# Modulated, gated two-branch block with an S5 scan and layer norms

A Trainium2 kernel in Tile, and a series of changes to it. Each change is traced through the code, then its result is given.

The prologue loads `x` into `xn[s][h]`, eight column blocks by two token halves. It normalizes each block on the vector engine with the `lnw` statistics, transposes 128-column groups on the tensor engine and lets `modulate` write the split pair `xT[h][k]`. The unit loop then calls `pro_main` three times per unit, accumulating in the six PSUM banks `vb[b][h]`, while `matvec` and `mods` produce the modulation terms `ss[:, s]` from the streamed `ada` tiles. `xn` and `xT` share the sixteen slots of each tag `slot0` and `slot1`, and weight chunks pass through `wraw` into `whi` and `wlo`. Later phases run projections, the S5 scan and the output products. The kernel writes no semaphores: recorded reads and writes of each tile order the engines.

## The inputs

The reference program's inputs, by name, type and shape:

~~~text
x: float32 [1, 1024, 2048]
c: float32 [1, 2048]
ctx: float32 [1, 256, 2048]
c_ctx: float32 [2048]
w_ada: float32 [1, 2048, 6144]
b_ada: float32 [1, 6144]
w_in: float32 [1, 2048, 5120]
sgu_ln_g: float32 [1, 1024]
sgu_ln_b: float32 [1, 1024]
w_spatial: float32 [1, 8, 128, 128]
b_spatial: float32 [1, 8, 128]
s5_lam_re: float32 [1, 2, 64, 64]
s5_lam_im: float32 [1, 2, 64, 64]
s5_log_step: float32 [1, 2, 64]
s5_b_re: float32 [1, 2, 64, 64, 16]
s5_b_im: float32 [1, 2, 64, 64, 16]
s5_c_re: float32 [1, 2, 64, 16, 64]
s5_c_im: float32 [1, 2, 64, 16, 64]
s5_d: float32 [1, 1024]
w_glu: float32 [1, 1024, 1024]
b_glu: float32 [1, 1024]
w_out: float32 [1, 2048, 2048]
ln_g: float32 [1, 2048]
ln_b: float32 [1, 2048]
~~~

## The kernel

This version passes the check below. Parts that the changes do not touch are left out, as marked.

~~~python
import math
from contextlib import ExitStack
import numpy as np
import concourse.bass as bass
import concourse.tile as tile
from concourse import mybir
from concourse.masks import make_identity
FT = mybir.dt.float32
FR = mybir.dt.float32r
I32 = mybir.dt.int32
AF = mybir.ActivationFunctionType
OP = mybir.AluOpType
AX = mybir.AxisListType
G = 64
GU = 2
NU = (G + GU - 1) // GU
F = 53
KC, KL = 32, 128
NK = KC + KL
def dap(t, offset, ap):
    return bass.AP(tensor=t.tensor, offset=t.offset + offset, ap=[list(a) for a in ap])
def split_consts(v, bits):
    c1 = np.float32(math.floor(v * 2 ** bits) / 2 ** bits)
    r = v - float(c1)
    e = math.floor(math.log2(r))
    c2 = np.float32(math.floor(r * 2 ** (bits - e)) / 2 ** (bits - e)) if r else np.float32(0)
    c3 = np.float32(r - float(c2))
    return float(c1), float(c2), float(c3)
class S5:
    def __init__(self, nc, ins, dram, ident):
        self.nc, self.ins, self.d, self.ident = nc, ins, dram, ident
    def params(self, pool):
        t = pool.tile([128, 3, 64], FT, name="lam")
        for i, n in enumerate(("lam_re", "lam_im", "lstep")):
            self.nc.sync.dma_start(t[:, i], self.ins[n])
        self.lam = t[:, 0], t[:, 1], t[:, 2]
    def cmul(self, eng, o_re, o_im, a_re, a_im, b_re, b_im, t1, t2):
        eng.tensor_mul(t1, a_re, b_re)
        eng.tensor_mul(t2, a_im, b_im)
        eng.tensor_sub(o_re, t1, t2)
        eng.tensor_mul(t1, a_re, b_im)
        eng.tensor_mul(t2, a_im, b_re)
        eng.tensor_add(o_im, t1, t2)
    def exp_parts(self, s, x):
        nc, v = self.nc, self.nc.vector
        M = float(np.float32(1.5 * 2 ** 23))
# ... lines 47 to 59 left out
    def tables(self, pool, psum):
# ... lines 61 to 63 left out
        def s(name, dt=FT, shape=(128, 64)):
            return pool.tile(list(shape), dt, name="t_" + name)
        lr, li, ls = self.lam
        tab = pool.tile([128, G, F], FT, name="tab")
# ... lines 68 to 76 left out
        M = float(np.float32(1.5 * 2 ** 23))
# ... lines 78 to 100 left out
        pr = pool.tile([128, 9, 64], FT, name="pr")
        pi = pool.tile([128, 9, 64], FT, name="pi")
        t1 = pool.tile([128, 10, 64], FT, name="t1")
        t2 = pool.tile([128, 10, 64], FT, name="t2")
# ... lines 105 to 135 left out
        def square(r, i):
            v.tensor_mul(a, r, i)
            v.scalar_tensor_tensor(b, i, -2.0, i, op0=OP.mult, op1=OP.mult)
            v.tensor_scalar(r, b, 1.0, None, op0=OP.add)
            v.tensor_scalar(i, a, 2.0, None, op0=OP.mult)
        def unit(r, i):
            v.tensor_mul(a, r, r)
            v.tensor_mul(b, i, i)
            v.tensor_add(a, a, b)
            v.tensor_scalar(a, a, -0.5, 1.5, op0=OP.mult, op1=OP.add)
            v.tensor_mul(r, r, a)
            v.tensor_mul(i, i, a)
# ... lines 148 to 173 left out
        for h in range(2):
            gs = slice(32 * h, 32 * h + 32)
            bt = pool.tile([128, 32, 2, 16], FT, name="bt", tag="scr", bufs=2)
# ... lines 177 to 183 left out
        yr, yi = (pool.tile([128, 16, 64], FT, name=x, tag="scr", bufs=2) for x in ("yr", "yi"))
# ... lines 185 to 218 left out
        w = [pool.tile([128, 16, 64], FT, name=x, tag="scr", bufs=2) for x in ("qr", "qi")]
# ... lines 220 to 242 left out
    def setup(self, pool, psum):
# ... lines 244 to 246 left out
        for i in range(2):
            b = pool.tile([128, GU, 2, 34], FT, name=f"bblk{i}", bufs=1)
            nc.vector.memset(b, 0.0)
            self.bb.append(b)
        self.eye = pool.tile([128, 16], FT, name="eye", bufs=1)
        nc.sync.dma_start(self.eye, self.ins["eye"])
        self.dsk = pool.tile([128, NU], FT, name="dsk", bufs=1)
        nc.sync.dma_start(self.dsk, self.ins["dsk"])
        self.st = {}
    def t(self, shape, name, bufs=None):
        return self.pool.tile(shape, FT, name=name, bufs=bufs)
# ... lines 258 to 274 left out
    def load_u(self, u):
        nc, d = self.nc, self.d
        z = self.st[u]
        g0, n = z["g0"], z["n"]
        z["u"] = self.t([128, GU, NK], "uu")
        nc.sync.dma_start(z["u"][:, :n], dap(d["ub"], g0 * 128 * NK, [[NK, 128], [128 * NK, n], [1, NK]]))
    def make_t(self, u):
# ... lines 282 to 287 left out
        P = [z["tab"][:, :n, 10 * k:10 * k + 10].unsqueeze(3).to_broadcast([128, n, 10, 16]) for k in range(2)]
        C = [z["c"][:, :n, k][:, :, None].to_broadcast([128, n, 10, 16]) for k in range(2)]
# ... lines 290 to 299 left out
    def make_e(self, u):
# ... lines 301 to 306 left out
        X = [z["rot"][:, :n, 26 * k:10 + 26 * k].unsqueeze(3).to_broadcast([128, n, 10, 16]) for k in range(2)]
        Y = [z["rot"][:, :n, 10 + 26 * k:26 + 26 * k][:, :, None].to_broadcast([128, n, 10, 16]) for k in range(2)]
# ... lines 309 to 329 left out
    def pe_z(self, u):
        nc = self.nc
        z = self.st[u]
        ps = z["zps"] = self.psum([128, 512])
        b = z["bblk"]
        for k, T in enumerate((z["tr"], z["ti"])):
            for q in range(GU):
                for h in range(2):
                    nc.tensor.matmul(ps[64 * q + 32 * h:64 * q + 32 * h + 32, 0:72], b[:, q, k, 1:33],
                                     T[:, q].rearrange("p i c -> p (i c)")[:, 72 * h:72 * h + 72],
                                     start=(k == 0), stop=(k == 1 and h == 1), skip_group_check=True)
        for k, T in enumerate((z["tr"], z["ti"])):
            for q in range(GU):
                nc.tensor.matmul(ps[64 * q:64 * q + 32, 0:16], b[64:128, q, k, 0:32], T[64:128, q, 9],
                                 start=False, stop=(k == 1), skip_group_check=True)
    def evac_z(self, u):
        nc, d = self.nc, self.d
        z = self.st[u]
        zs = self.t([128, 72], "zs")
        ps = z["zps"]
        nc.vector.scalar_tensor_tensor(zs[:, 0:16], self.eye, self.dsk[:, u:u + 1], ps[:, 0:16],
                                       op0=OP.mult, op1=OP.add)
        nc.scalar.activation(zs[:, 16:72], ps[:, 16:72], AF.Copy)
        for q in range(GU):
            nc.scalar.dma_start(dap(d["z5"], (z["g0"] + q) * 32 * 144, [[72, 2], [144, 32], [1, 72]]),
                                zs[64 * q:64 * q + 64])
    def load_k(self, u):
        nc, d = self.nc, self.d
        z = self.st[u]
        n, g0 = z["n"], z["g0"]
        z["k"] = self.t([128, GU, 128], "uk")
        for g in range(n):
            nc.sync.dma_start(z["k"][:, g], dap(d["z5"], (g0 + g) * 32 * 144 + 32, [[16, 8], [288, 16], [1, 128]]))
    def pe_b(self, u):
        nc = self.nc
        z = self.st[u]
        n = z["n"]
        z["b"] = [self.psum([128, GU, NK]) for _ in range(2)]
        for g in range(n):
            for k, w in enumerate((z["wr"], z["wi"])):
                nc.tensor.matmul(z["b"][k][:, g], w[:, g], z["u"][:, g], start=True, stop=True)
    def rot(self, u):
# ... lines 372 to 374 left out
        P = z["p"] = [self.t([128, GU, NK], f"p{k}", 1) for k in range(4)]
# ... lines 376 to 384 left out
    def scan(self, u):
# ... lines 386 to 388 left out
        P = z["p"]
# ... lines 390 to 398 left out
    def back(self, u):
# ... lines 400 to 402 left out
        P = z["p"]
# ... lines 404 to 414 left out
    def pe_y(self, u):
        nc = self.nc
        z = self.st[u]
        n = z["n"]
        y = z["y"] = self.psum([128, GU, 128])
        for g in range(n):
            nc.tensor.matmul(y[:, g], z["k"][:, g], z["u"][:, g, KC:NK], start=True, stop=False)
            for T, S in ((z["tr"], z["sr"]), (z["ti"], z["si"])):
                nc.tensor.matmul(y[:, g], T[:, g, 1:9].rearrange("p i c -> p (i c)"), S[:, g], start=False,
                                 stop=T is z["ti"])
    def evac_y(self, u):
        nc, d = self.nc, self.d
        z = self.st.pop(u)
        n, g0 = z["n"], z["g0"]
        ys = self.t([128, GU, 128], "ys")
        nc.scalar.activation(ys[:, :n], z["y"][:, :n], AF.Gelu)
        for g in range(n):
            nc.scalar.dma_start(dap(d["y5"], (g0 + g) * 16384, [[128, 8], [1024, 16], [1, 128]]), ys[:, g])
def s5_host(i):
    C = np.ascontiguousarray
    def dp(a):
        return C(a[0].transpose(0, 2, 1).reshape(128, G))
    o = {}
    o["lam_re"], o["lam_im"] = dp(i["s5_lam_re"]), dp(i["s5_lam_im"])
    o["lstep"] = C(np.broadcast_to(i["s5_log_step"][0][:, None, :], (2, 64, G)).reshape(128, G))
    b = np.stack([i["s5_b_re"][0], i["s5_b_im"][0]])
    o["b_dp"] = C(b.transpose(1, 3, 2, 0, 4).reshape(128, G, 2, 16))
# ... lines 442 to 451 left out
    o["dsk"], o["eye"] = d2, e2
    return o
D = 2048
SEQ, CTX = 1024, 256
ALPHA = float(2.0 ** 0.25)
EPS = 1e-6
class Meter:
    def __init__(self, clock, name, engine):
        self._c, self._n, self._e = clock, name, engine
    def __getattr__(self, op):
        f = getattr(self._e, op)
        if op == "dma_start" or not callable(f):
            return f
        def g(*args, **kw):
            r = f(*args, **kw)
            out = args[0] if args else kw["out"]
            n = 1
            for d in out.shape[1:]:
                n *= d
            c = self._c
            if self._n == "pe":
                src = args[2] if len(args) > 2 and op == "matmul" else args[1]
                rate = 0.42 if src.dtype == FR else (1.7 if op == "matmul" else 0.85)
                c.pe += max(n, 64) * rate * (0.5 if out.shape[0] < 64 else 1.0)
            elif self._n == "dve":
                c.dve = max(c.dve, c.pe) + (n + 130) / 0.96
            elif self._n == "pool":
                c.pool = max(c.pool, c.pe) + n * 2.2 + 160
            else:
                c.act = max(c.act, c.pe) + n * 0.85 + 220
            return r
        return g
class Clock:
    pe = dve = pool = act = 0.0
class Metered:
    def __init__(self, nc):
        self.clock = c = Clock()
        self._nc = nc
        self.vector, self.scalar = Meter(c, "dve", nc.vector), Meter(c, "act", nc.scalar)
        self.tensor, self.gpsimd, self.sync = Meter(c, "pe", nc.tensor), Meter(c, "pool", nc.gpsimd), nc.sync
    def __getattr__(self, n):
        return getattr(self._nc, n)
class Weights:
    def __init__(self, nc, pool, chunks):
        self.nc, self.pool, self.chunks = nc, pool, chunks
        self.raw, self.hl, self.cuts = {}, {}, {}
        self.nl = self.ns = 0
    def load_to(self, i):
        while self.nl <= min(i, len(self.chunks) - 1):
            t = self.raw[self.nl] = self.alloc_raw(self.nl)
            self.nc.sync.dma_start(t, self.chunks[self.nl])
            self.nl += 1
    def split_to(self, i):
        self.load_to(i)
        while self.ns <= min(i, len(self.chunks) - 1):
            t = self.raw.pop(self.ns)
            hi, lo = self.alloc(self.ns)
            n = t.shape[1] // self.cuts.get(self.ns, 1)
            for c in range(0, t.shape[1], n):
                c = slice(c, c + n)
                self.nc.scalar.activation(hi[:, c], t[:, c], AF.Copy)
                self.nc.vector.tensor_sub(lo[:, c], t[:, c], hi[:, c].bitcast(FT))
            self.hl[self.ns] = (hi, lo)
            self.ns += 1
    def get(self, i):
        self.split_to(i)
        return self.hl.pop(i)
def build(tc, a, out, scratch):
    nc = Metered(tc.nc)
    ck = nc.clock
    V, S, T, P, SP = nc.vector, nc.scalar, nc.tensor, nc.gpsimd, nc.sync
    es = ExitStack()
    consts = es.enter_context(tc.tile_pool(name="consts", bufs=1))
    slots = es.enter_context(tc.tile_pool(name="slots", bufs=16))
    wpool = es.enter_context(tc.tile_pool(name="wpool", bufs=2))
    pp_es = ExitStack()
    pp = pp_es.enter_context(tc.tile_pool(name="pp", bufs=1, space=bass.MemoryType.PSUM))
    es.enter_context(tc.manual_schedule())
    def bank(tag, bufs):
        return pp.tile([128, 512], FT, name=tag, tag=tag, bufs=bufs)
    def slot(dt, name, h):
        return slots.tile([128, 1024], dt, name=name, tag=f"slot{h}", bufs=16)
    def parts(name, h):
        t = slot(FR, name, h)
        return t[:, 0:512], t[:, 512:1024]
    chunks, first = [], {}
    blocks = ([("v", m) for m in range(4)] + [("zb", 0)] + [("ub", m) for m in range(8)]
# ... lines 539 to 541 left out
    def add(key, src):
        first[key] = len(chunks)
        chunks.append(src)
# ... lines 545 to 556 left out
    W = Weights(nc, wpool, chunks)
    def walloc(i):
        if i >= first["out", 1, 7, 0]:
            return [slot(FR, n, 0) for n in ("whi", "wlo")]
        p, n_ = (pro_p, 3) if i in (0, 1, 2, 5) else (wpool, 2)
        return [p.tile([128, 1024], FR, name=n, bufs=n_) for n in ("whi", "wlo")]
    W.alloc = walloc
    W.cuts[6] = 2
    W.alloc_raw = lambda i: wpool.tile([128, 1024], FT, name="wraw", tag="whi" if i == 2 else "wraw")
    def wget(key, held=0):
        i = first[key]
        r = W.get(i)
        W.load_to(i + 2 - held)
        if not held:
            W.split_to(i + 1)
        return r
    tasks = []
    def pump(n=1):
        for _ in range(n):
            for t in list(tasks):
                if next(t, StopIteration) is StopIteration:
                    tasks.remove(t)
    def wait(n):
        for _ in range(n):
            yield
    def until(t):
        while ck.pe < t:
            yield
    def room(ahead=2500):
        while ck.dve > ck.pe + ahead:
            yield
    def start(t):
        if next(t, StopIteration) is not StopIteration:
            tasks.insert(0, t)
    def drain(*ts):
        while any(t in tasks for t in ts) if ts else tasks:
            ck.pe += 1300
            pump()
    io = consts.tile([128, 256], FT, name="io")
# ... lines 596 to 598 left out
    ss = consts.tile([128, 8, 4, 2], FT, name="ss")
    bada = consts.tile([128, 8, 4], FT, name="bada")
    SP.dma_start(bada, a["b_mod"])
    vecs = consts.tile([128, 3, 8], FT, name="vecs")
    SP.dma_start(vecs, a["vecs"])
    cc = consts.tile([128, 2, 16], FT, name="cc")
    SP.dma_start(cc, a["cc"])
    sc = consts.tile([128, 2, 16], FT, name="sc")
    S.activation(sc, cc, AF.Silu)
    stats = consts.tile([128, 8, 8, 6], FT, name="stats")
    lnw = consts.tile([128, 8, 6], FT, name="lnw")
    def rsqrt(var, r, t):
        V.tensor_scalar(var, var, EPS, None, op0=OP.add)
        S.activation(t, var, AF.Sqrt)
        V.reciprocal(r, t)
        V.tensor_mul(t, r, r)
        V.tensor_mul(t, t, var)
        V.tensor_scalar(t, t, -0.5, 1.5, op0=OP.mult, op1=OP.add)
        V.tensor_mul(r, r, t)
    def ln_finish(n0, n1, groups=8):
        for n in range(n0, n1):
            V.bn_aggr(lnw[:, n, 0:2], stats[:, n, :groups])
        rsqrt(lnw[:, n0:n1, 1], lnw[:, n0:n1, 2], lnw[:, n0:n1, 3])
    pro = ExitStack()
    pro_p = pro.enter_context(tc.tile_pool(name="pro", bufs=1))
    cs = pro_p.tile([128, 16, 32], FT, name="cs")
    V.memset(cs, 0.0)
    for m in range(2):
        V.tensor_copy(cs[:, :, m], sc[:, m])
    xn = [[slot(FT, "xn", h).rearrange("p (t c) -> p t c", t=4) for h in range(2)] for _ in range(8)]
    def x_in(h, s0, s1):
        for s in range(s0, s1):
            SP.dma_start(xn[s][h], dap(a["x"], h * 512 * D + s * 256, [[D, 128], [128 * D, 4], [1, 256]]))
    ada = {}
    def ada_load(j):
        if j < 64:
            ada[j] = (wpool.tile([128, 2, 512], FT, name="ada", tag=("whi", "wlo", "wlo")[j - 5]) if 5 <= j < 8 else
                      pro_p.tile([128, 2, 512], FT, name="ada", bufs=5))
            SP.dma_start(ada[j], a["w_mod"][j // 8, j // 2 % 4][:, j % 2 * 2:j % 2 * 2 + 2])
    def norm(s, h, ts=range(4)):
        for t in ts:
            V.tensor_scalar(xn[s][h][:, t], xn[s][h][:, t], lnw[:, 4 * h + t, 0:1], lnw[:, 4 * h + t, 2:3],
                            op0=OP.subtract, op1=OP.mult)
    def x_stats(h, s0, s1):
        for s in range(s0, s1):
            for t in range(4):
                V.bn_stats(stats[:, 4 * h + t, s], xn[s][h][:, t])
    mvb = {}
    def matvec(s, i0, i1):
        for i in range(i0, i1):
            if i == 0:
                mvb[s] = bank("sy", 1)
            n = 8 * s + i
            t = ada.pop(n)
            for j in range(2):
                q = i % 2 * 2 + j
                T.matmul(mvb[s][32 * q:32 * q + 32], cs[:, 2 * i + j], t[:, j], start=(i < 2), stop=(i > 5),
                         skip_group_check=True)
            if not 5 <= n < 8:
                ada_load(n + (8 if n < 5 else 5))
            if i == 7:
                mvs = mvb[s, 1] = pro_p.tile([128, 512], FT, name="mvs")
                S.activation(mvs, mvb[s], AF.Copy)
    def mods(s):
        mvs = mvb[s, 1]
        pt = bank("sy", 1)
        for b in range(4):
            T.transpose(pt[:, b * 128:b * 128 + 128], mvs[:, b * 128:b * 128 + 128], ident)
        red = ss[:, s]
        V.tensor_reduce(red, pt.rearrange("p (b q m) -> p b m q", b=4, q=4)[:, :, 0:2], axis=AX.X, op=OP.add)
        V.tensor_add(red, red, bada[:, s].unsqueeze(2).to_broadcast([128, 4, 2]))
        V.tensor_scalar(ss[:, s, 2:4], ss[:, s, 2:4], 1.0, None, op0=OP.add)
    xT = [{}, {}]
    halves = [slice(0, 512), slice(512, 1024)]
    def turn(k, h, tag="ps"):
        tp = bank(tag, 1)
        for t in range(4):
            T.transpose(tp[:, t * 128:t * 128 + 128], xn[k // 2][h][:, t, (k % 2) * 128:(k % 2) * 128 + 128], ident)
        return tp
    def modulate(k, h, tp):
        sh, sl = ss[:, k // 2, k % 2, 0:1], ss[:, k // 2, 2 + k % 2, 0:1]
        hi, lo = xT[h][k] = parts("xT", h)
        xm = pro_p.tile([128, 512], FT, name="xm")
        S.activation(xm, tp, AF.Identity, bias=sh, scale=sl)
        S.activation(hi, xm, AF.Copy)
        V.tensor_sub(lo, xm, hi.bitcast(FT))
    def kstep(banks, wt, k, st, en):
        for p_, (i, j) in enumerate(((0, 0), (0, 1), (1, 0))):
            for o, x in banks:
                T.matmul(o, wt[i], x[k][j], start=st and p_ == 0, stop=en and p_ == 2,
                         skip_group_check=True)
    def block(key, order=(0, 1), extra=None):
        o = [bank("mm", 4) for _ in range(2)]
        e = bank("ps", 1) if extra else None
        n = 0
        for c in order:
            hi, lo = wget((key, c))
            for kk in range(8):
                k = 8 * c + kk
                wt = (hi[:, kk * 128:kk * 128 + 128], lo[:, kk * 128:kk * 128 + 128])
                bs = list(zip(o, xT))
                if extra:
                    bs.append((e[:, :256], extra))
                kstep(bs, wt, k, n == 0, n == 15)
                n += 1
                pump()
        return o, e
    vb = [[bank(*x) for _ in range(2)] for x in (("mm", 4), ("mm", 4), ("sb", 2))]
    wt0 = {}
    def pro_main(k, h, b):
        c, kk = divmod(k, 8)
        if (b, c) not in wt0:
            wt0[b, c] = W.get(first[("v", b), c])
        hi, lo = wt0[b, c]
        wt = (hi[:, kk * 128:kk * 128 + 128], lo[:, kk * 128:kk * 128 + 128])
        kstep([(vb[b][h], xT[h])], wt, k, k == 0, k == 15)
    units = [(k, h) for h in range(2) for k in range(4)] + [(k, h) for k in range(4, 16) for h in range(2)]
    norms = [(s, h, t) for s in range(2, 8) for h in range(2) if (s > 3 or h) for t in (0, 2)]
    x_in(0, 0, 8)
    for j in range(8):
        ada_load(j)
    raw3 = [W.alloc_raw(b) for b in range(3)]
    for b in range(3):
        W.hl[b] = walloc(b)
    W.nl = W.ns = 3
    def w3_load(c):
        for b in range(3):
            SP.dma_start(raw3[b][:, halves[c]], chunks[b][:, halves[c]])
    def w3_split(b, c):
        hi, lo = (w[:, halves[c]] for w in w3[b])
        S.activation(hi, raw3[b][:, halves[c]], AF.Copy)
        V.tensor_sub(lo, raw3[b][:, halves[c]], hi.bitcast(FT))
    w3 = dict(W.hl)
    w3_load(0)
    x_stats(0, 0, 8)
    ln_finish(0, 4)
    for s in range(4):
        norm(s, 0)
    matvec(0, 0, 8)
    x_in(1, 0, 4)
    tp = turn(*units[0])
    mods(0)
    modulate(*units[0], tp)
    w3_split(0, 0)
    for i, (k, h) in enumerate(units):
        nxt = units[i + 1] if i < 31 else None
        if nxt and i not in (2, 3):
            tp = turn(*nxt)
        if i > 7 and i % 4 == 2 and i < 28:
            matvec(i // 4 + 1, 6, 8)
        pro_main(k, h, 0)
        if nxt and i not in (1, 3):
            modulate(*nxt, tp)
        if i == 0:
            for b in (1, 2):
                w3_split(b, 0)
        if 2 < i < 6:
            w3_split(i - 3, 1)
        if i == 28:
            S.activation(cs[:, 0, 0:1], cs[:, 0, 0:1], AF.Gelu)
        if i == 0:
            matvec(1, 0, 3)
            x_in(1, 4, 8)
            w3_load(1)
        if i == 15:
            W.split_to(5)
            W.load_to(7)
        if i == 31:
            W.split_to(6)
        pro_main(k, h, 1)
        pro_main(k, h, 2)
        if i == 1:
            x_stats(1, 0, 4)
            matvec(1, 3, 8)
            mods(1)
            modulate(*nxt, tp)
            tp = turn(*units[3], "sy")
        if i == 2:
            x_stats(1, 4, 8)
            ln_finish(4, 8)
            norm(0, 1)
        if i == 3:
            matvec(2, 0, 4)
            tp = turn(*nxt)
            modulate(*nxt, tp)
            norm(1, 1)
        if i > 3:
            for s, x, t in norms[:1]:
                norm(s, x, (t, t + 1))
            del norms[:1]
        if i in (4, 5):
            matvec(2, 2 * i - 4, 2 * i - 2)
        if i > 6 and i < 27 and i % 4 != 2:
            j = (i + 1) % 4 * 2
            matvec((i + 1) // 4 + 1, j, j + 2)
        if i > 3 and i < 28 and i % 4 == 2:
            mods(i // 4 + 1)
        if i == 6:
            W.load_to(4)
        if i in (9, 13):
            W.split_to(3 + (i > 9))
            W.load_to(5 + (i > 9))
    pro.close()
    st_es = ExitStack()
    st_p = st_es.enter_context(tc.tile_pool(name="st", bufs=1))
    def v_out(m, o):
        vg = st_p.tile([128, 1024], FT, name="vg", tag="sta")
        for h in range(2):
            S.activation(vg[:, halves[h]], o[h], AF.Gelu)
        vt = st_p.tile([128, 8, 128], FT, name="vt", tag="stb")
        yield from wait(2)
        for h in range(2):
            pt = bank("ps", 1)
            for i in range(4):
                T.transpose(pt[:, i * 128:i * 128 + 128], vg[:, (4 * h + i) * 128:(4 * h + i) * 128 + 128], ident)
            yield
            S.activation(vt[:, 4 * h:4 * h + 4].rearrange("p a b -> p (a b)"), pt, AF.Copy)
            for i in range(4):
                V.bn_stats(stats[:, 4 * h + i, m], vt[:, 4 * h + i])
            yield
        S.dma_start(scratch["v"][m], vt)
    def v_first():
        for b in (0, 2, 1):
            yield from v_out(b, vb[b])
        while len(vb) < 4:
            yield
        yield from v_out(3, vb[3])
    vf = v_first()
    next(vf)
    tasks.append(vf)
    def zb_out(m, o):
        zs = st_p.tile([128, 1024], FT, name="szb", tag="stb")
        for c in range(2):
            S.activation(zs[:, halves[c]], o[c], AF.Silu)
        S.dma_start(scratch["sz"][m], zs)
    cx_es = ExitStack()
    cT_p = cx_es.enter_context(tc.tile_pool(name="cT", bufs=1))
    cT = cT_p.tile([128, 16, 2, 256], FR, name="cT")
    cxT = {k: (cT[:, k, 0], cT[:, k, 1]) for k in range(16)}
    cl_es = ExitStack()
    cl_p = cl_es.enter_context(tc.tile_pool(name="cl", bufs=1))
    cstat = consts.tile([128, 4, 6], FT, name="cstat")
    cw = consts.tile([128, 4], FT, name="cw")
    def ctx_task():
        for t in range(2):
            cl = cl_p.tile([128, 2048], FT, name="cl")
# ... lines 845 to 853 left out
            for k0 in range(0, 16, 4):
                tp = bank("sb", 2)
                for q in range(4):
                    k = k0 + q
                    T.transpose(tp[:, q * 128:q * 128 + 128], cl[:, k * 128:k * 128 + 128], ident)
                yield
                for q in range(4):
                    k = k0 + q
                    sh, sl = ss[:, k // 2, k % 2, 1:2], ss[:, k // 2, 2 + k % 2, 1:2]
                    x = tp[:, q * 128:q * 128 + 128]
                    hi, lo = (c[:, t * 128:t * 128 + 128] for c in cxT[k])
                    xm = cl_p.tile([128, 128], FT, name="xm", bufs=2)
                    S.activation(xm, x, AF.Identity, bias=sh, scale=sl)
                    S.activation(hi, xm, AF.Copy)
                    V.tensor_sub(lo, xm, hi.bitcast(FT))
                yield
    s5 = S5(nc, a, scratch, ident)
# ... lines 871 to 873 left out
    o, _ = block(("v", 3))
    vb.append(o)
    o, _ = block(("zb", 0))
    drain()
# ... lines 878 to 880 left out
    us_p = us_es.enter_context(tc.tile_pool(name="us", bufs=2))
    def bias_task():
        for h in range(8):
            ws = us_p.tile([128, 128], FT, name="ws")
            SP.dma_start(ws, a["w_sp"][h])
            bs = us_p.tile([128, 128], FT, name="bs", bufs=1)
            SP.dma_start(bs, dap(a["b_sp"], h * 128, [[0, 128], [1, 128]]))
            yield from wait(4)
            rs = bank("sy", 1)
            T.matmul(rs[:, :128], ones, ws, start=True, stop=True)
            yield from wait(2)
            V.scalar_tensor_tensor(bs, rs[:, :128], vecs[:, 1, h:h + 1], bs, op0=OP.mult, op1=OP.add)
            S.dma_start(scratch["bp"][h], bs)
    def gate_task():
        for c in range(2):
            cols = slice(1024 * c, 1024 * c + 1024)
            acc = st_p.tile([128, 1024], FT, name="acc", tag="sta")
            w = {}
            def load(i):
                w[i] = (st_p.tile([128, 1024], FT, name="gw", tag="stb") if i % 2 else
                        us_p.tile([128, 1024], FT, name="gw", bufs=1))
                SP.dma_start(w[i], a["w_gate"][i * 128:i * 128 + 128, cols])
            load(0)
            for i in range(16):
# ... lines 905 to 907 left out
                if i:
                    V.scalar_tensor_tensor(acc, w[i], sc[:, 0, i:i + 1], acc, op0=OP.mult, op1=OP.add)
                else:
                    V.tensor_scalar(acc, w[0], sc[:, 0, 0:1], None, op0=OP.mult)
                yield
            br = us_p.tile([128, 1024], FT, name="gw", bufs=1)
            SP.dma_start(br[0:1], a["b_gate"][None, cols])
            yield from wait(3)
            for h in halves:
                ps = bank("sb", 2)
                T.matmul(ps, ones, acc[:, h], start=True, stop=True)
                yield
                V.tensor_add(br[0:1, h], ps[0:1], br[0:1, h])
            SP.dma_start(scratch["gate"][None, cols], br[0:1])
    def ub_evac(m, o, e):
        us = us_p.tile([128, 8, NK], FT, name="us", bufs=1)
        S.activation(us[:, :, 0:KC].rearrange("p j k -> p k j"), e[:, :256].rearrange("p (k j) -> p k j", j=8), AF.Copy)
        for h in range(2):
            S.activation(us[:, :, KC + 64 * h:KC + 64 * h + 64].rearrange("p j k -> p k j"),
                         o[h].rearrange("p (k j) -> p k j", j=8), AF.Copy)
        for j in range(8):
            S.dma_start(dap(scratch["ub"], (8 * m * 128 + 16 * (7 - j)) * NK, [[128 * NK, 8], [NK, 16], [1, NK]]), us[:, j])
# ... lines 930 to 938 left out
    def s5_task():
        with tc.tile_pool(name="tab", bufs=1) as tp:
            for t in s5.tables(tp, lambda sh: bank("sb", 2).rearrange("p (a b) -> p a b", a=sh[1])):
                if t == "sync":
                    yield from until(ck.dve + 1000)
                else:
                    yield from room(2500)
        sp = s5_es.enter_context(tc.tile_pool(name="s5", bufs=2))
        def psum(shape):
            t = bank("sb", 2) if len(shape) == 3 and shape[2] == NK else bank("sy", 1)
            if len(shape) == 2:
                return t
            n = shape[1] * shape[2]
            return t[:, :n].rearrange("p (a b) -> p a b", a=shape[1])
        s5.setup(sp, psum)
        s5.load(0)
# ... lines 955 to 1013 left out
    s2 = s2_es.enter_context(tc.tile_pool(name="s2", bufs=1))
# ... lines 1015 to 1018 left out
    def head_in(h):
        vh = s2.tile([128, 8, 128], FT, name="vh")
        SP.dma_start(vh, scratch["v"][h])
        ws = s2.tile([128, 128], FT, name="wsp")
        SP.dma_start(ws, a["w_sp"][h])
        bp = s2.tile([128, 128], FT, name="bp")
# ... lines 1025 to 1031 left out
    def head_out(h, ug, zs):
        vh, ws, bp = hv.pop(h)
        yield from wait(2)
        for c in range(2):
            mx = bank("ps", 1)
            for n in range(4):
                T.matmul(mx[:, n * 128:n * 128 + 128], vh[:, 4 * c + n], ws, start=True, stop=True)
            yield
            tm = s2.tile([128, 4, 128], FT, name="tm")
            V.scalar_tensor_tensor(tm, mx.rearrange("p (a b) -> p a b", a=4), vecs[:, 0, h:h + 1],
                                   bp[:, None, :].to_broadcast([128, 4, 128]), op0=OP.mult, op1=OP.add)
            tf = tm.rearrange("p a b -> p (a b)")
            V.tensor_mul(tf, tf, ug[:, halves[c]])
            yield
            V.tensor_mul(ug[:, halves[c]], tf, zs[:, halves[c]])
            yield from wait(3)
        SP.dma_start(scratch["ya"][h], ug)
        if h < 7:
            yield from head_in(h + 1)
    def v_last(o):
        yield from v_out(7, o)
        ln_finish(0, 8)
        yield from head_in(0)
    for m in range(4, 8):
        o, _ = block(("v", m))
        start(v_last(o) if m == 7 else v_out(m, o))
    for h in range(8):
        o, _ = block(("u", h))
        ug = st_p.tile([128, 1024], FT, name="ug", tag="sta")
        for c in range(2):
            S.activation(ug[:, halves[c]], o[c], AF.Gelu)
        o, _ = block(("za", h))
        zs = st_p.tile([128, 1024], FT, name="zs", tag="stb")
        for c in range(2):
            S.activation(zs[:, halves[c]], o[c], AF.Silu)
        ho = head_out(h, ug, zs)
        start(ho)
    y5 = [{}, {}]
    def y5_task(p):
        yr = {}
        for k in range(8):
            yr[k] = p.tile([128, 8, 128], FT, name="yr", bufs=8)
            SP.dma_start(yr[k], scratch["y5"][128 * k:128 * k + 128].rearrange("p (j k) -> p j k", j=8))
            yield
        for k in range(8):
            nat = yr[k].rearrange("p j k -> p k j")
            for h in range(2):
                y5[h][k] = parts("y5", h)
                hi, lo = (x.rearrange("p (k j) -> p k j", j=8) for x in y5[h][k])
                S.activation(hi, nat[:, 64 * h:64 * h + 64], AF.Copy)
                V.tensor_sub(lo, nat[:, 64 * h:64 * h + 64], hi.bitcast(FT))
            yield
    g1_es = ExitStack()
    for m in range(1, 8):
        if m == 7:
# ... lines 1087 to 1089 left out
            tasks.append(y5_task(g1_es.enter_context(tc.tile_pool(name="g1", bufs=1))))
# ... lines 1091 to 1099 left out
    pp2 = pp_es.enter_context(tc.tile_pool(name="pp2", bufs=8, space=bass.MemoryType.PSUM))
    def bank2():
        return pp2.tile([128, 512], FT, name="mo")
    z0_es = ExitStack()
    z0_p = z0_es.enter_context(tc.tile_pool(name="z0", bufs=2))
    z0 = z0_p.tile([128, 4, 2048], FT, name="z0", bufs=1)
    g_es = ExitStack()
    gp = g_es.enter_context(tc.tile_pool(name="gp", bufs=2))
    yT = [{}, {}]
    yar = {}
    def x_load(t):
        SP.dma_start(z0[:, t], a["x"][t * 128:t * 128 + 128])
    for m in range(8):
        o = [bank2() for _ in range(2)]
        hi, lo = wget(("glu", m))
        sz = gp.tile([128, 1024], FT, name="sz", bufs=1)
        SP.dma_start(sz, scratch["sz"][m])
        y = [gp.tile([128, 512], FT, name="yy") for _ in range(2)]
        for h in range(2):
            V.tensor_add(y[h], y5[h][m][0].bitcast(FT), y5[h][m][1].bitcast(FT))
            V.tensor_mul(y[h], y[h], sz[:, halves[h]])
        for k in range(8):
            wt = (hi[:, k * 128:k * 128 + 128], lo[:, k * 128:k * 128 + 128])
            kstep(list(zip(o, y5)), wt, k, k == 0, k == 7)
        sg = [gp.tile([128, 512], FT, name="sg") for _ in range(2)]
        for h in range(2):
            S.activation(sg[h], o[h], AF.Sigmoid, bias=vecs[:, 2, m:m + 1])
        if m == 7:
            W.split_to(first["out", 0, 0, 1])
# ... lines 1129 to 1138 left out
    def ya_task(p):
        for h in range(2):
# ... lines 1141 to 1147 left out
            if h == 0:
                x_load(3)
                for m in range(8):
                    yar[1, m] = p.tile([128, 512], FT, name="yar", bufs=8)
                    SP.dma_start(yar[1, m], scratch["ya"][m][:, halves[1]])
                    yield
    def out_mm(oo, k, kk, wt, t, st, en):
        y = yT[t // 4][k]
        for p_, (i, j) in enumerate(((0, 0), (0, 1), (1, 0))):
            T.matmul(oo, y[i][:, t % 4 * 128:t % 4 * 128 + 128], wt[j][:, kk * 256:kk * 256 + 256],
                     start=st and p_ == 0, stop=en and p_ == 2, skip_group_check=True)
    def residual(n, t, z, ps, gt):
        nt = z.shape[1]
        V.tensor_mul(ps, ps, gt[:, None, :].to_broadcast([128, nt, 256]))
        V.scalar_tensor_tensor(z, z, ALPHA, ps, op0=OP.mult, op1=OP.add)
        for i in range(nt):
            V.bn_stats(stats[:, t + i, n], z[:, i])
    def gate(n):
        gt = z0_p.tile([128, 256], FT, name="gt")
        SP.dma_start(gt, dap(scratch["gate"], 256 * n, [[0, 128], [1, 256]]))
        return gt
# ... lines 1169 to 1187 left out
    yp = yp_es.enter_context(tc.tile_pool(name="yp", bufs=1))
    yt = ya_task(yp)
    tasks.append(yt)
    for n in range(8):
        out_block(0, n, lambda n, t, ps, gt: residual(n, t, z0[:, t:t + 2, 256 * n:256 * n + 256], ps, gt))
        if n == 3:
# ... lines 1194 to 1196 left out
            fp = f_es.enter_context(tc.tile_pool(name="fp", bufs=1))
            lng = fp.tile([128, 2048], FT, name="lng")
            SP.dma_start(lng, dap(a["ln_g"], 0, [[0, 128], [1, 2048]]))
        if n == 4:
            lnb = fp.tile([128, 2048], FT, name="lnb")
            SP.dma_start(lnb, dap(a["ln_b"], 0, [[0, 128], [1, 2048]]))
    z1 = {}
    def z1_task():
        for i in range(2):
            for t in range(4):
                z1[t, i] = slot(FT, "z1", 0)
                SP.dma_start(z1[t, i], a["x"][512 + t * 128:640 + t * 128, 1024 * i:1024 * i + 1024])
                yield
                yield
    def finish(t, z, cols, on_pool):
        m, r = lnw[:, t, 0:1], lnw[:, t, 2:3]
        V.scalar_tensor_tensor(z, z, m, lng[:, cols], op0=OP.subtract, op1=OP.mult)
        if on_pool:
            S.activation(z, z, AF.Identity, bias=0.0, scale=r)
            P.tensor_add(z, z, lnb[:, cols])
        else:
            V.scalar_tensor_tensor(z, z, r, lnb[:, cols], op0=OP.mult, op1=OP.add)
    def ln_task():
        ln_finish(0, 4)
        yield
        for t in range(4):
            for i in range(2):
                c = slice(1024 * i, 1024 * i + 1024)
                finish(t, z0[:, t, c], c, True)
                yield from wait(4)
            SP.dma_start(out[t * 128:t * 128 + 128], z0[:, t])
    def z1_sum(n, t, ps, gt):
        for i in range(2):
            z = z1[t + i, n // 4][:, n % 4 * 256:n % 4 * 256 + 256]
            residual(n, 4 + t + i, z[:, None], ps[:, i:i + 1], gt)
# ... lines 1232 to 1253 left out
def host(i):
    C = np.ascontiguousarray
# ... lines 1256 to 1274 left out
SCRATCH = dict(gate=(2048,), bp=(8, 128, 128), pf=(8, G, 2, 128), tab=(2, 128, G, F), z5=(G, 16, 2, 144), ub=(G, 128, NK), y5=(1024, 1024),
               v=(8, 128, 8, 128), ya=(8, 128, 1024), sz=(8, 128, 1024))
def program(nc, tc, aps, out):
    scratch = {n: nc.dram_tensor(f"tmp_{n}", list(s), FT, kind="Internal").ap() for n, s in SCRATCH.items()}
    build(tc, aps, out, scratch)
def kernel(**inputs):
# ... lines 1281 to 1285 left out
    for name, arr in laid.items():
        arrays[f"in_{name}_dram"] = arr
        aps[name] = nc.dram_tensor(f"in_{name}_dram", arr.shape, mybir.dt.from_np(arr.dtype), kind="ExternalInput").ap()
    out = nc.dram_tensor("out_0_dram", (1, SEQ, D), FT, kind="ExternalOutput").ap()
# ... lines 1290 to 1294 left out
~~~

## The check

Each version is built for the chip and then run in the instruction-level simulator with its race detector on. The run must end, and the outputs must be finite and agree with the reference within bounds. A version can fail by a data race (a PSUM bank conflict among them), a semaphore race, a deadlock, NaN or inf, wrong values, a read of memory that it has not written, or a refusal by the build. The simulator fills memory that was never written with NaN and refuses most reads of bytes that still belong to an earlier tile. Tile gives a tile its slot at its first write; tiles of one tag take their slots in the order in which the code first writes them, while other ready work may be reordered; a deadlock over slots is found when the kernel is built.

## Change 1, to the kernel above

~~~diff
--- before.py
+++ after.py
@@ -670,16 +670,25 @@
         V.tensor_scalar(ss[:, s, 2:4], ss[:, s, 2:4], 1.0, None, op0=OP.add)
     xT = [{}, {}]
     halves = [slice(0, 512), slice(512, 1024)]
-    def turn(k, h, tag="ps"):
-        tp = bank(tag, 1)
+    def turn(k, h, tag="ps", to=None):
+        if h == 0 and k > 3 and to is None:
+            return turned(k)
+        tp = bank(tag, 1) if to is None else to
         for t in range(4):
             T.transpose(tp[:, t * 128:t * 128 + 128], xn[k // 2][h][:, t, (k % 2) * 128:(k % 2) * 128 + 128], ident)
         return tp
+    def turned(k):
+        return xn[k // 2][0].rearrange("p t c -> p (t c)")[:, halves[k % 2]]
+    def turn_early(s, banks):
+        for j in range(2):
+            turn(2 * s + j, 0, to=banks[j])
+        for j in range(2):
+            S.activation(turned(2 * s + j), banks[j], AF.Copy)
     def modulate(k, h, tp):
         sh, sl = ss[:, k // 2, k % 2, 0:1], ss[:, k // 2, 2 + k % 2, 0:1]
-        hi, lo = xT[h][k] = parts("xT", h)
         xm = pro_p.tile([128, 512], FT, name="xm")
         S.activation(xm, tp, AF.Identity, bias=sh, scale=sl)
+        hi, lo = xT[h][k] = parts("xT", h)
         S.activation(hi, xm, AF.Copy)
         V.tensor_sub(lo, xm, hi.bitcast(FT))
     def kstep(banks, wt, k, st, en):
@@ -713,7 +722,7 @@
         wt = (hi[:, kk * 128:kk * 128 + 128], lo[:, kk * 128:kk * 128 + 128])
         kstep([(vb[b][h], xT[h])], wt, k, k == 0, k == 15)
     units = [(k, h) for h in range(2) for k in range(4)] + [(k, h) for k in range(4, 16) for h in range(2)]
-    norms = [(s, h, t) for s in range(2, 8) for h in range(2) if (s > 3 or h) for t in (0, 2)]
+    norms = [(s, h, t) for s in range(2, 8) for h in range(2) if h for t in (0, 2)]
     x_in(0, 0, 8)
     for j in range(8):
         ada_load(j)
@@ -732,9 +741,11 @@
     w3_load(0)
     x_stats(0, 0, 8)
     ln_finish(0, 4)
-    for s in range(4):
-        norm(s, 0)
-    matvec(0, 0, 8)
+    for i in range(8):
+        norm(i, 0)
+        matvec(0, i, i + 1)
+        if i > 1:
+            turn_early(i, [vb[b][1] for b in ((0, 1) if i % 2 else (2, 0))])
     x_in(1, 0, 4)
     tp = turn(*units[0])
     mods(0)
~~~

The change normalizes all of `xn[s][0]` up front, transposes blocks two to seven early through `vb[b][1]`, copies them back in place, and lets `turn` return those SBUF views. Two things are to be checked: whether both transposes of a block read `xn[s][0]` before either copy overwrites it, and whether the `vb[b][1]` banks are copied out before `pro_main` accumulates in them.

`turn_early(s, banks)` first issues eight `T.transpose` calls. With `j` 0 they read columns 0 to 127 of all four `t` into `banks[0]`, with `j` 1 columns 128 to 255 into `banks[1]`. Both `S.activation(turned(2 * s + j), banks[j], AF.Copy)` lines stand after all eight. Copy 0 rewrites `t` 0 and 1, copy 1 rewrites `t` 2 and 3. Each therefore overwrites the input of four transposes and depends on those four reads, so no transpose sees a replaced half.

The calls run for `i` 2 to 7, before the unit loop. Odd rounds use `vb[0][1]` and `vb[1][1]`, even rounds `vb[2][1]` and `vb[0][1]`, and each reuse waits for the earlier copy. Units 0 to 3 have `h` equal to 0. Unit 4, `(0, 1)`, is the first to touch these banks, and its `start` is true; the Trainium skill's "PSUM — Partial Sum Buffer" says such a matmul overwrites. By then all twelve copies have read their banks. `turned(k)` holds channels on partitions and 512 tokens in columns, as `modulate` needs.

Verdict: it passes the check.

Result: the version passed the check.

## Change 2, on top of change 1

~~~diff
--- before.py
+++ after.py
@@ -684,10 +684,11 @@
             turn(2 * s + j, 0, to=banks[j])
         for j in range(2):
             S.activation(turned(2 * s + j), banks[j], AF.Copy)
-    def modulate(k, h, tp):
+    def modulate(n):
+        k, h = units[n]
         sh, sl = ss[:, k // 2, k % 2, 0:1], ss[:, k // 2, 2 + k % 2, 0:1]
         xm = pro_p.tile([128, 512], FT, name="xm")
-        S.activation(xm, tp, AF.Identity, bias=sh, scale=sl)
+        S.activation(xm, tp.pop(n), AF.Identity, bias=sh, scale=sl)
         hi, lo = xT[h][k] = parts("xT", h)
         S.activation(hi, xm, AF.Copy)
         V.tensor_sub(lo, xm, hi.bitcast(FT))
@@ -722,7 +723,10 @@
         wt = (hi[:, kk * 128:kk * 128 + 128], lo[:, kk * 128:kk * 128 + 128])
         kstep([(vb[b][h], xT[h])], wt, k, k == 0, k == 15)
     units = [(k, h) for h in range(2) for k in range(4)] + [(k, h) for k in range(4, 16) for h in range(2)]
-    norms = [(s, h, t) for s in range(2, 8) for h in range(2) if h for t in (0, 2)]
+    EARLY0 = {4: 2, 5: 3, 6: 4}
+    EARLY1 = {3: 5, 4: 6, 5: 7}
+    def early(s):
+        turn_early(s, [vb[b][1] for b in ((0, 1) if s % 2 else (2, 0))])
     x_in(0, 0, 8)
     for j in range(8):
         ada_load(j)
@@ -741,74 +745,82 @@
     w3_load(0)
     x_stats(0, 0, 8)
     ln_finish(0, 4)
+    for j in range(2):
+        norm(j, 0)
     for i in range(8):
-        norm(i, 0)
+        if i < 6:
+            norm(i + 2, 0)
         matvec(0, i, i + 1)
-        if i > 1:
-            turn_early(i, [vb[b][1] for b in ((0, 1) if i % 2 else (2, 0))])
+        if i in EARLY0:
+            early(EARLY0[i])
     x_in(1, 0, 4)
-    tp = turn(*units[0])
+    tp = {0: turn(*units[0])}
     mods(0)
-    modulate(*units[0], tp)
+    modulate(0)
     w3_split(0, 0)
     for i, (k, h) in enumerate(units):
-        nxt = units[i + 1] if i < 31 else None
-        if nxt and i not in (2, 3):
-            tp = turn(*nxt)
-        if i > 7 and i % 4 == 2 and i < 28:
-            matvec(i // 4 + 1, 6, 8)
+        ahead = [i + 1] if i < 6 else [7, 8] if i == 6 else [i + 2] if i < 30 else []
+        for n in ahead:
+            if i not in (2, 3):
+                tp[n] = turn(*units[n])
+        if i > 8 and i % 4 == 1 and i < 26:
+            matvec((i + 3) // 4, 6, 8)
         pro_main(k, h, 0)
-        if nxt and i not in (1, 3):
-            modulate(*nxt, tp)
+        for n in ahead:
+            if i not in (1, 3):
+                modulate(n)
         if i == 0:
-            for b in (1, 2):
-                w3_split(b, 0)
-        if 2 < i < 6:
-            w3_split(i - 3, 1)
-        if i == 28:
-            S.activation(cs[:, 0, 0:1], cs[:, 0, 0:1], AF.Gelu)
-        if i == 0:
+            w3_split(1, 0)
+            w3_split(2, 0)
             matvec(1, 0, 3)
             x_in(1, 4, 8)
             w3_load(1)
+        if 2 < i < 6:
+            w3_split(i - 3, 1)
         if i == 15:
             W.split_to(5)
-            W.load_to(7)
+        if i == 28:
+            S.activation(cs[:, 0, 0:1], cs[:, 0, 0:1], AF.Gelu)
         if i == 31:
             W.split_to(6)
         pro_main(k, h, 1)
         pro_main(k, h, 2)
         if i == 1:
             x_stats(1, 0, 4)
-            matvec(1, 3, 8)
+            for j in range(3, 8):
+                matvec(1, j, j + 1)
+                if j in EARLY1:
+                    early(EARLY1[j])
             mods(1)
-            modulate(*nxt, tp)
-            tp = turn(*units[3], "sy")
+            modulate(2)
+            tp[3] = turn(*units[3], "sy")
         if i == 2:
             x_stats(1, 4, 8)
             ln_finish(4, 8)
             norm(0, 1)
         if i == 3:
             matvec(2, 0, 4)
-            tp = turn(*nxt)
-            modulate(*nxt, tp)
+            tp[4] = turn(*units[4])
+            modulate(4)
             norm(1, 1)
-        if i > 3:
-            for s, x, t in norms[:1]:
-                norm(s, x, (t, t + 1))
-            del norms[:1]
+        if 3 < i < 16:
+            s = i // 2
+            norm(s, 1, (i % 2 * 2, i % 2 * 2 + 1))
         if i in (4, 5):
             matvec(2, 2 * i - 4, 2 * i - 2)
-        if i > 6 and i < 27 and i % 4 != 2:
-            j = (i + 1) % 4 * 2
-            matvec((i + 1) // 4 + 1, j, j + 2)
-        if i > 3 and i < 28 and i % 4 == 2:
-            mods(i // 4 + 1)
+        if i > 5 and i < 25 and i % 4 != 1:
+            j = (i + 2) % 4 * 2
+            matvec((i + 6) // 4, j, j + 2)
+        if i > 4 and i < 26 and i % 4 == 1:
+            mods((i + 3) // 4)
         if i == 6:
             W.load_to(4)
         if i in (9, 13):
             W.split_to(3 + (i > 9))
-            W.load_to(5 + (i > 9))
+        if i == 10:
+            W.load_to(5)
+        if i == 25:
+            W.load_to(7)
     pro.close()
     st_es = ExitStack()
     st_p = st_es.enter_context(tc.tile_pool(name="st", bufs=1))
~~~

The change keys `tp` by unit, runs `turn` and `modulate` up to two units ahead, spreads the early transposes through the `matvec` calls, and shifts norms and weight loads. Two things are to be checked: whether `mods` writes each `ss[:, s]` before the advanced `modulate` reads it, and whether every `early` use of `vb[b][1]` ends before `pro_main` first accumulates with `h` equal to 1.

From `s` equal to 2, block `s` covers units `4s` to `4s + 3`. `modulate(8)` runs at `i` 6, and from `i` 7 the call is `modulate(i + 2)`, so `ss[:, s]` is first read at iteration `4s - 2`. `mods((i + 3) // 4)` runs at iterations 5, 9, 13, 17, 21 and 25, which is `4s - 3`, after the last two `matvec` steps of that block in the same iteration. For block 1, `modulate(2)` is skipped in the middle of iteration 1 and stands directly after `mods(1)`. `mods(0)` precedes `modulate(0)`. Every read follows its write.

`EARLY0` handles blocks 2, 3 and 4 in the start-up loop, and `EARLY1` blocks 5, 6 and 7 at the end of iteration 1. Each `early` issues its two copies out of the banks before it returns. Iterations 0 to 3 accumulate units `(0, 0)` to `(3, 0)` in `vb[b][0]`. The first `h` equal to 1 is unit 4 at iteration 4, three iterations after the last copy was issued, and its `start` overwrites the bank.

Verdict: it passes the check.

Result: the version passed the check.

## Change 3, on top of change 1

~~~diff
--- before.py
+++ after.py
@@ -722,7 +722,7 @@
         wt = (hi[:, kk * 128:kk * 128 + 128], lo[:, kk * 128:kk * 128 + 128])
         kstep([(vb[b][h], xT[h])], wt, k, k == 0, k == 15)
     units = [(k, h) for h in range(2) for k in range(4)] + [(k, h) for k in range(4, 16) for h in range(2)]
-    norms = [(s, h, t) for s in range(2, 8) for h in range(2) if h for t in (0, 2)]
+    norms = [(s, h, t) for s in range(2, 8) for h in range(2) if (s > 3 or h) for t in (0, 2)]
     x_in(0, 0, 8)
     for j in range(8):
         ada_load(j)
~~~

The change restores to `norms` the `h` equal to 0 entries for blocks four to seven, so the unit loop calls `norm` on them. Two things are to be checked: whether each of `xn[4][0]` to `xn[7][0]` is normalized exactly once, in the layout `lnw` describes, and whether each `norm(s, 1)` still precedes the `turn` that reads `xn[s][1]`.

In the version it starts from, the start-up loop calls `norm(i, 0)` for all eight blocks, and `turn_early` then replaces blocks 2 to 7 by their transposes, with channels on partitions and tokens in columns. The restored entries call `norm(s, 0, ...)` again for `s` 4 to 7, at iterations `4s - 8` and `4s - 7`: 8 and 9 for block 4. `modulate` first reads block `s` at iteration `4s - 1`, 15 for block 4, so it reads the result of the second call.

That call uses `lnw[:, 4 * h + t, 0:1]` and `lnw[:, 4 * h + t, 2:3]`, one mean and one factor per partition, where partition `p` stands for token `128 * t + p`. In the data partition `p` is now a channel. Each normalized value has the mean of an unrelated token subtracted and is scaled by that token's factor.

The entries with `h` equal to 1 end at iterations 5 and 7 for blocks 2 and 3 and at `4s - 5` afterwards, before `turn` reads them at `4s`. That place holds, but eight column groups of tokens 0 to 511 carry wrong values.

Verdict: it gives wrong values.

Result: the version gave wrong values.

~~~text
output 0 (1, 1024, 2048): relative error 2.314e-02 (under 2e-2 is asked for); farthest at (0, 381, 1207): -7.021852970123291 for 1.1516038179397583
~~~

## Change 4, on top of change 2

~~~diff
--- before.py
+++ after.py
@@ -775,12 +775,9 @@
             matvec(1, 0, 3)
             x_in(1, 4, 8)
             w3_load(1)
-        if 2 < i < 6:
-            w3_split(i - 3, 1)
         if i == 15:
             W.split_to(5)
-        if i == 28:
-            S.activation(cs[:, 0, 0:1], cs[:, 0, 0:1], AF.Gelu)
+            W.load_to(7)
         if i == 31:
             W.split_to(6)
         pro_main(k, h, 1)
~~~

The change removes the in-loop `w3_split(i - 3, 1)` calls and the `AF.Gelu` activation on `cs`, and adds `W.load_to(7)` at unit 15. Two things are to be checked: whether the `wraw` slots for chunks 6 and 7 can be released by that point, and whether columns `halves[1]` of every `w3` tile are written before `pro_main` reads them.

Tag `wraw` has two slots, first held by `raw3[0]` and `raw3[1]`, which nothing touches after `i` 0. `W.load_to(4)` at `i` 6 puts chunks 3 and 4 there. `W.split_to(3)` at `i` 9 reads out chunk 3, and chunk 5 follows at `i` 10. `W.split_to(4)` at `i` 13 and `W.split_to(5)` at `i` 15 read out the other two ahead of `W.load_to(7)`, so chunks 6 and 7 find both slots released. The dropped `AF.Gelu` line stood after the last `matvec` and fed no product.

`w3_split(b, c)` writes only `w[:, halves[c]]`. The calls that remain are `w3_split(0, 0)` before the loop and `w3_split(1, 0)` and `w3_split(2, 0)` at `i` 0, so only columns 0 to 511 of each `hi` and `lo` are written. `w3_load(1)` fills the second half of `raw3`, which nobody splits. Units 0 to 7 have `k` up to 3 and stay within column 511. Unit 8 is `(4, 0)`: `kk` is 4, and the first matmul of `pro_main(k, h, 0)` takes columns 512 to 639 of `hi`, which were never written.

Verdict: it reads memory that it has not written, or goes out of bounds.

Result: the version read memory that it had not written, or went out of bounds.

~~~text
RuntimeError: Attempt to read data for sbuf tensor whi_142 (id: 42) accessed memory that's uninitialized
~~~

## Change 5, on top of change 1

~~~diff
--- before.py
+++ after.py
@@ -741,11 +741,9 @@
     w3_load(0)
     x_stats(0, 0, 8)
     ln_finish(0, 4)
-    for i in range(8):
-        norm(i, 0)
-        matvec(0, i, i + 1)
-        if i > 1:
-            turn_early(i, [vb[b][1] for b in ((0, 1) if i % 2 else (2, 0))])
+    for s in range(4):
+        norm(s, 0)
+    matvec(0, 0, 8)
     x_in(1, 0, 4)
     tp = turn(*units[0])
     mods(0)
~~~

The change replaces the start-up loop with `norm` on blocks zero to three and one `matvec(0, 0, 8)` call, leaving `turn`, `turned` and `norms` as they were. Two things are to be checked: whether `turned(k)` returns data already transposed in place when `modulate` reads it, and whether `xn[4][0]` to `xn[7][0]` are normalized before that read.

For `h` equal to 0 and `k` above 3, `turn` issues no transpose: it returns `turned(k)`, a view of 512 columns of `xn[k // 2][0]`. The view is right only if `turn_early` has stored the transposed block there, and the diff removes its only caller. At `i` 7 `turn(*nxt)` for unit 8, `(4, 0)`, returns columns 0 to 511 of `xn[2][0]` as `norm` left them: tokens on partitions, with row tiles `t` 0 and 1 of all 256 channels side by side. The shape `[128, 512]` fits, so `modulate` accepts it and applies the per-channel `sh` and `sl` by token. `xT[0][4]` then enters `pro_main` with tokens on the contraction axis. The same holds for every `k` from 4 to 15.

The start-up lines call `norm(s, 0)` for `s` 0 to 3, and `norms` holds only entries with `h` equal to 1. `xn[4][0]` to `xn[7][0]` are therefore never normalized, a second fault. It is met later: `modulate` first reads block 4 at `i` 15. Twelve of the sixteen channel groups for tokens 0 to 511 are wrong.

Verdict: it gives wrong values.

Result: the version gave wrong values.

~~~text
output 0 (1, 1024, 2048): relative error 9.503e-01 (under 2e-2 is asked for); farthest at (0, 162, 974): -121.31114959716797 for 104.81783294677734
~~~
